# A change to a kernel

A Trainium2 kernel in raw Bass. Each change is traced through the code before it is run; then its result is given, and at the end why.

## The inputs

From the reference program:

~~~python
D_MODEL = 1024
BATCH = 1
SEQ = 512
DEPTH = 2
N_MIXERS = 2
N_NSA_LAYERS = (DEPTH + N_MIXERS - 1) // N_MIXERS
N_DIFF_LAYERS = DEPTH // N_MIXERS
REL_BUCKETS = 32
REL_MAX_DIST = 128
N_BIAS_MAPS = 16
NSA_HEADS = 16
NSA_GROUPS = 4
NSA_HPG = NSA_HEADS // NSA_GROUPS
NSA_HEAD_DIM = D_MODEL // NSA_HEADS
NSA_WIDTH = NSA_HEADS * NSA_HEAD_DIM
NSA_KV = NSA_GROUPS * NSA_HEAD_DIM
CMP_BLOCK = 32
CMP_STRIDE = 16
CMP_HIDDEN = 2 * NSA_HEAD_DIM
SEL_BLOCK = 64
SEL_TOPK = 8
WINDOW = 512
NSA_QBLOCK = 64
NSA_SPLIT_SIZES = [NSA_WIDTH] + [NSA_KV] * 6 + [3 * NSA_HEADS, NSA_WIDTH]
NSA_IN = sum(NSA_SPLIT_SIZES)
DIFF_HEADS = 8
DIFF_HALF = D_MODEL // (2 * DIFF_HEADS)
DIFF_VDIM = 2 * DIFF_HALF
DIFF_WIDTH = DIFF_HEADS * DIFF_VDIM
DIFF_IN = 4 * DIFF_WIDTH
DIFF_QBLOCK = 128
NEG = -1e30
BIG = 1e9
EPS = 1e-6
GRID_W = 64
NA_WIN_ROWS = 8
NA_WIN_COLS = 16
NA_HEADS = 16
NA_HEAD_DIM = D_MODEL // NA_HEADS
MLA_HEADS = 16
MLA_Q_RANK = 384
MLA_KV_RANK = 256
MLA_NOPE = 64
def setup_inputs(seed=0):
    out = dict(first_inputs(seed))
    for name, value in second_inputs(seed + 1).items():
        if name != "x":
            out[name + "_2"] = value
    return out
def setup_inputs(seed=0):
    import zlib
    import numpy as np
    out = dict(_drawn_inputs(seed))
    spreads = {}
    factors = {'diff_lambda_k1': 3.055,
     'diff_lambda_k2': 2.743,
     'norm_g_2': 6.584,
     'na_rpb_2': 8.0,
     'mla_q_norm_2': 8.0,
     'mla_kv_norm_2': 8.0,
     'ple_norm_2': 115.894}
    for name, (base, spread) in spreads.items():
        noise = np.random.default_rng([zlib.crc32(name.encode()), seed]).standard_normal(out[name].shape)
        drawn = base * np.exp(spread * noise) if base else spread * noise
        out[name] = __import__('jax').numpy.asarray(drawn.astype(out[name].dtype))
    for name, factor in factors.items():
        out[name] = (out[name] * factor).astype(out[name].dtype)
    return out
~~~

## The kernel

This version passes the check below. Parts that the changes do not touch are left out, as marked.

~~~python
from contextlib import ExitStack
import numpy as np
import concourse.bass as bass
from concourse import mybir
F32 = mybir.dt.float32
F32R = mybir.dt.float32r
ALU = mybir.AluOpType
ACT = mybir.ActivationFunctionType
AX = mybir.AxisListType.X
P = 128
D = 1024
T = 512
NT = T // P
# ... lines 14 to 19 left out
HEADS = 16
# ... lines 21 to 31 left out
RUNS = {}
N_UNITS = 0
N_BLOCKS = 0
def _run(name, blocks, nks, width, mode, k0=0, parts=None):
# ... lines 36 to 38 left out
    RUNS[name] = dict(name=name, blocks=blocks, nks=nks, width=width, mode=mode, k0=k0, parts=parts,
                      unit=N_UNITS, block=N_BLOCKS, taker=taker,
                      taken=sum(4 * r["parts"] for r in RUNS.values() if r["taker"] == taker),
# ... lines 42 to 76 left out
def _program(nc, A, out):
    with ExitStack() as ctx:
        def sb(name, cols, dt=F32):
            return ctx.enter_context(nc.sbuf_tensor(name, [P, cols], dt))
        def sem(name):
            return ctx.enter_context(nc.semaphore(name))
# ... lines 83 to 124 left out
        psum = ctx.enter_context(nc.psum_tensor("psum", [P, 8, 512], F32))
        def bank(n, width=512):
            return psum[:, n, 0:width]
        def at(off, width=512, lo=0, hi=P):
            return arena[lo:hi, bass.ds(off, width)] if not isinstance(off, int) else arena[lo:hi, off:off + width]
        QT, KT, V, Z = 0, 4096, 8192, 12288
        TAIL = 16384
        w_loaded = [sem(f"w_loaded{b}") for b in range(SLOTS)]
        w_high, w_ready = sem("w_high"), sem("w_ready")
        w_used = sem("w_used")
        bank_done = sem("bank_done")
        bank_free = {"act": sem("bank_free_act"), "dve": sem("bank_free_dve")}
# ... lines 137 to 141 left out
        def done(who, ins):
            own[who][1] += 1
            ins.then_inc(own[who][0], 1)
        def settle(who, eng):
            eng.wait_ge(own[who][0], own[who][1])
        split_hi = sem("split_hi")
        x_spilled, x_back = sem("x_spilled"), sem("x_back")
        block = ctx.enter_context(nc.Block())
# ... lines 150 to 181 left out
        na_flow = Flow("na", [(u, h, 2 * h + r, near_tiles[2 * h + r]) for u in range(HEADS // 2)
                              for h in range(2) for r in range(2)], 1, "na_k")
        mla_flow = Flow("mla", full_steps(HEADS // 2), 1)
# ... lines 185 to 215 left out
        chain_normed, chain_turned = sem("chain_normed"), sem("chain_turned")
# ... lines 217 to 220 left out
        ple_chains = (Chain(3, 12288, pre=5), Chain(5, 12288, pre=8))
        mla_chain, final_chain = Chain(4, 0, pre=6), Chain(6, 0, pre=9)
# ... lines 223 to 232 left out
        def _(sp):
            def unit(n):
# ... lines 235 to 241 left out
            for n in range(SLOTS, N_UNITS):
# ... lines 243 to 247 left out
                if n == RUNS["mla_out"]["unit"] + 1:
                    sp.wait_ge(mla_flow.scored, 2 * mla_flow.steps)
                unit(n)
            for t in range(NT):
                sp.wait_ge(chain_normed, final_chain.n + t + 1)
                sp.dma_start(out[t * P:(t + 1) * P, :], at(final_chain.xn + t * D, D)).then_inc(out_written, 16)
# ... lines 254 to 256 left out
        def split_high(act, n, part=0, parts=1):
# ... lines 258 to 263 left out
        def split_low(pool, n, part=None, parts=4):
            b = SLOT[n]
            pool.wait_ge(w_high, n + 1)
            c = slice(0, UNIT) if part is None else piece(part, parts)
            low = nc.gpsimd.tensor_tensor(w_lo[b][:, c], w_raw[b][:, c], w_hi[b][:, c].bitcast(F32), ALU.subtract)
            if part in (None, parts - 1):
                low.then_inc(w_ready, 1)
        def next_unit(run, i, a):
            return run["unit"] + len(run["nks"]) * (i if run["parts"] == run["blocks"] else 0) + a + 2
        def wait_bank(pe, run, i, j):
            other = "dve" if run["taker"] == "act" else "act"
            pe.wait_ge(bank_free[run["taker"]], run["taken"] + 4 * i + j + 1)
            pe.wait_ge(bank_free[other], run["others"] + j + 1)
# ... lines 277 to 279 left out
        def products(pe, run, i, a, j, banks=4, gated_by=None, between=None, base=0):
            w, nk, u = run["width"], run["nks"][a], len(run["nks"])
            wide = run["parts"] > run["blocks"]
            k0, first = run["k0"] + sum(run["nks"][:a]), 512 * i if wide else 0
            b = SLOT[run["unit"] + a + (0 if wide else u * i)]
            for k in range(nk):
                if between is not None and k == nk // 2:
                    between()
                if gated_by is not None and j == 0:
                    pe.wait_ge(gated_by.gated, gated_by.groups_until(k0 + k))
                for wl, ul in ((0, 1), (1, 0), (0, 0)):
                    ww = (w_lo if wl else w_hi)[b]
                    uu = u_lo if ul else u_hi
                    at_u = (k0 + k) * T
                    if gated_by is not None:
                        uu, at_u = split, at_u + (QL if ul else QH)
                    if wide:
                        uu, at_u = split, WIDE_FROM[run["name"]][ul] + k * T
                    c = k * w + first
                    if run["mode"] == "features":
                        rows = min(w, P)
                        lhs, rhs = ww[:, c + j * P:c + j * P + rows], uu[:, at_u:at_u + T]
                        dst = psum[0:rows, base + j, :]
                    else:
                        lhs, rhs = uu[:, at_u + j * P:at_u + (j + 1) * P], ww[:, c:c + min(w, 512)]
                        dst = bank(j, min(w, 512))
                    mm = nc.tensor.matmul(dst, lhs, rhs, start=(a == 0 and k == 0 and (wl, ul) == (0, 1)),
                                          stop=(a + 1 == u and k + 1 == nk and (wl, ul) == (0, 0)))
            return mm
        def project_tensor(pe, name, banks=4, gated_by=None, only=None, between=None, begun=False, base=0):
            run = RUNS[name]
            u = len(run["nks"])
            for i in only or range(run["parts"]):
                for a in range(1 if begun else 0, u):
                    pe.wait_ge(w_ready, run["unit"] + (0 if run["parts"] > run["blocks"] else u * i) + a + 1)
                    for j in range(banks):
                        if a == 0:
                            wait_bank(pe, run, i, j)
                        mm = products(pe, run, i, a, j, banks, gated_by,
                                      between.get((i, a, j)) if between else None, base=base)
                        if a + 1 == u:
                            mm.then_inc(bank_done, 4 // banks)
                    if a + 1 < u:
                        mm.then_inc(w_used, 1)
        def begin_last(pe, f):
            run = RUNS[f.last]
            pe.wait_ge(w_ready, run["unit"] + 3)
            for j in range(NT):
                mm = products(pe, run, 1, 0, j, base=4)
            mm.then_inc(w_used, 1)
        def last_keys(pe, f, j):
            run = RUNS[f.last]
            pe.wait_ge(w_ready, run["unit"] + 4)
            products(pe, run, 1, 1, j, base=4).then_inc(bank_done, 1)
        def last_taken(f, j):
            return 4 + RUNS[f.last]["taken"] + 4 + j + 1
        def last_keys_high(act, f, j):
            act.wait_ge(bank_done, 4 * (RUNS[f.last]["block"] + 1) + j + 1)
            at_ = KH + (4 + j) * T
            nc.scalar.activation(split[:, at_:at_ + T], bank(4 + j), ACT.Copy).then_inc(split_hi, 1)
        def last_keys_low(dve, f, nth, j):
            dve.wait_ge(split_hi, 4 * (nth + 1) + j + 1)
            hi_, lo_ = KH + (4 + j) * T, KL + (4 + j) * T
            nc.vector.tensor_tensor(split[:, lo_:lo_ + T], bank(4 + j), split[:, hi_:hi_ + T].bitcast(F32), ALU.subtract)\
                .then_inc(bank_free["dve"], 1)
# ... lines 345 to 350 left out
        def project_scalar(act, name, take=None, banks=4, halves=False, only=None, split_at=None):
            run = RUNS[name]
            wide = run["parts"] > run["blocks"]
            for i in only or range(run["parts"]):
                for a in range(len(run["nks"])):
                    if a + 1 == len(run["nks"]) and take:
                        for j in range(banks):
                            act.wait_ge(bank_done, 4 * (run["block"] + i) + (j + 1 if banks == 4 else 4))
                            if halves:
                                take(i, j).then_inc(split_hi, 1)
                            else:
                                take(i, j).then_inc(bank_free["act"], 4 // banks)
# ... lines 363 to 366 left out
        def last_z_scalar(act, name, take):
            run = RUNS[name]
            split_next(act, name, 1, 0)
            for j in range(NT):
# ... lines 371 to 373 left out
                act.wait_ge(bank_done, 4 * (run["block"] + 1) + j + 1)
                take(1, j).then_inc(bank_free["act"], 1)
        def project_vector(dve, name, take, banks=4, halves=False, only=None):
            run = RUNS[name]
            for i in only or range(run["parts"]):
                for j in range(banks):
                    dve.wait_ge(bank_done, 4 * (run["block"] + i) + (j + 1 if banks == 4 else 4))
                    take(i, j).then_inc(bank_free["dve"], 4 // banks if banks != 2 else 1 + 2 * j)
        def to_features(place, scale=1.0):
            def take(i, j):
                return nc.vector.tensor_scalar(at(place + j * T + i * 4 * T), bank(j), scale, None, ALU.mult)
            return take
        def to_tokens(place, row, width=512):
            def take(i, j):
                return nc.vector.tensor_scalar(at(place + j * row + i * 512, width), bank(j, width), 1.0, None, ALU.mult)
            return take
        def split_features_act(high, scale=1.0):
            def take(i, j):
                at_ = high + j * T + i * 4 * T
                return nc.scalar.activation(split[:, at_:at_ + T], bank(j), ACT.Copy, scale=scale)
            return take
        def split_features_dve(name, nth, high, low, scale=1.0):
            def take(i, j):
                nc.vector.wait_ge(split_hi, 4 * (nth + i) + j + 1)
                hi_, lo_ = high + j * T + i * 4 * T, low + j * T + i * 4 * T
                return nc.vector.scalar_tensor_tensor(out=split[:, lo_:lo_ + T], in0=bank(j), scalar=scale,
                                                      in1=split[:, hi_:hi_ + T].bitcast(F32), op0=ALU.mult, op1=ALU.subtract)
            return take
        def split_tokens_act(high):
            def take(i, j):
                at_ = high + j * D + i * 512
                return nc.scalar.activation(split[:, at_:at_ + 512], bank(j), ACT.Copy)
            return take
        def split_tokens_dve(nth, high, low):
            def take(i, j):
                nc.vector.wait_ge(split_hi, 4 * (nth + i) + j + 1)
                hi_, lo_ = high + j * D + i * 512, low + j * D + i * 512
                return nc.vector.scalar_tensor_tensor(out=split[:, lo_:lo_ + 512], in0=bank(j), scalar=1.0,
                                                      in1=split[:, hi_:hi_ + 512].bitcast(F32), op0=ALU.mult, op1=ALU.subtract)
# ... lines 413 to 422 left out
            def take(i, j):
                return nc.scalar.activation(place(0, i, j), bank_by_head(j), ACT.Copy)
            return take
        def split_heads_dve(nth, place):
            def take(i, j):
                nc.vector.wait_ge(split_hi, 4 * (nth + i) + j + 1)
                return nc.vector.tensor_tensor(place(1, i, j), bank_by_head(j), place(0, i, j).bitcast(F32), ALU.subtract)
# ... lines 430 to 439 left out
            def take(i, j):
                nc.vector.wait_ge(split_hi, 4 * (nth + i) + j + 1)
                q, w = ((lambda c: split[:, c:c + T])(part + (4 * i + j) * T) for part in (QH, QL))
                edge, middle = rotated(bank(j))
                nc.vector.scalar_tensor_tensor(out=w[:, P:T], in0=middle, scalar=0.125, in1=q[:, P:T].bitcast(F32),
                                               op0=ALU.mult, op1=ALU.subtract)
                return nc.vector.scalar_tensor_tensor(
                    out=w[:, 0:P].rearrange("p (s c) -> p s c", s=2), in0=edge, scalar=0.125,
                    in1=q[:, 0:P].rearrange("p (s c) -> p s c", s=2).bitcast(F32), op0=ALU.mult, op1=ALU.subtract)
# ... lines 449 to 457 left out
            def take(i, j):
                return nc.scalar.activation(at(place + j * T + i * 4 * T), bank(j), ACT.Silu)
# ... lines 460 to 475 left out
            return 4 + 2 * (t % 2) + h
        def turn_tile(pe, c, t):
            pe.wait_ge(chain_normed, c.n + t + 1)
            if t >= 2:
                pe.wait_ge(chain_low, c.two + 2 * (t - 1))
            for h in range(2):
                for k in range(4):
                    tr = nc.tensor.transpose(psum[:, turn_bank(t, h), k * P:(k + 1) * P],
# ... lines 484 to 489 stand in the diff
            for a, j, turning in order:
                pe.wait_ge(w_ready, run["unit"] + a + 1)
                if a == 0:
                    wait_bank(pe, run, 0, j)
                    pe.wait_ge(chain_low, c.two + 2 * (j + 1))
                mm = products(pe, run, 0, a, j, between=None if turning is None else lambda: turn_tile(pe, c, turning))
                if a == 0 and j == 3:
# ... lines 497 to 502 stand in the diff
                                 accum_out=stat_col(Y_LATE if i else Y_EARLY, j)).then_inc(chain_y_square, 1)
        def square_x(act, c, t):
            if c is first_chain:
                act.wait_ge(x_in[t], 16)
            elif c in ple_chains:
                act.wait_ge(bank_free["dve"], 4 + RUNS[("na_out", "mla_out")[ple_chains.index(c)]]["taken"] + 4 + t + 1)
            elif c.post is None:
                act.wait_ge(e_used, 8 * (c is final_chain) + 4 + 4 + t + 1)
            else:
                act.wait_ge(chain_summed, c.n - NT + t + 1)
            nc.scalar.activation(at((c.xn if c.post is None else Y) + t * D, D), x_tile(t, 0, D), ACT.Square, scale=1 / 32,
                                 accum_out=stat_col(X_SQUARE, t)).then_inc(chain_x_square, 1)
        def high_tile(act, c, t):
            for h in range(2):
                act.wait_ge(chain_turned, c.two + 2 * t + h + 1)
                nc.scalar.activation(turned_chunks(u_hi, t, h), bank(turn_bank(t, h)).rearrange("p (c t) -> p c t", c=4),
                                     ACT.Copy).then_inc(chain_high, 1)
        def split_next(act, name, i, a):
            split_high(act, next_unit(RUNS[name], i, a))
        def split_next_low(pool, name, i, a):
            split_low(pool, next_unit(RUNS[name], i, a))
        def chain_scalar(act, c, name):
            split_next(act, name, 0, 0)
            for j in range(NT):
                square_y(act, c, name, 0, j)
            split_next(act, name, 0, 1)
            split_next(act, name, 1, 0)
            square_y(act, c, name, 1, 0)
            square_x(act, c, 0)
# ... lines 532 to 574 left out
        def take_y(dve, c, i, j):
            dve.wait_ge(chain_y_square, c.y + 4 * i + j + 1)
            nc.vector.tensor_tensor(at(Y + j * D + i * 512), bank(j), gain[c.post % 2][:, i * 512:(i + 1) * 512], ALU.mult)\
                .then_inc(bank_free["dve"], 1)
        def add_y(dve, c, name, t):
            run = RUNS[name]
            dve.wait_ge(bank_free["dve"], 4 + run["taken"] + 4 + t + 1)
            dve.wait_ge(chain_y_rstd, c.n - NT + t + 1)
            nc.vector.scalar_tensor_tensor(out=x_tile(t, 0, D), in0=at(Y + t * D, D), scalar=stat_col(Y_RSTD, t),
                                           in1=x_tile(t, 0, D), op0=ALU.mult, op1=ALU.add).then_inc(chain_summed, 1)
        def norm_tile(dve, c, t):
            dve.wait_ge(chain_x_rstd, c.n + t + 1)
            nc.vector.scalar_tensor_tensor(out=at(c.xn + t * D, D), in0=x_tile(t, 0, D), scalar=stat_col(X_RSTD, t),
                                           in1=gain[c.pre % 2][:], op0=ALU.mult, op1=ALU.mult).then_inc(chain_normed, 1)
        def low_tile(dve, c, t):
            for h in range(2):
                dve.wait_ge(chain_high, c.two + 2 * t + h + 1)
                nc.vector.tensor_tensor(turned_chunks(u_lo, t, h), bank(turn_bank(t, h)).rearrange("p (c t) -> p c t", c=4),
                                        turned_chunks(u_hi, t, h).bitcast(F32), ALU.subtract).then_inc(chain_low, 1)
# ... lines 594 to 615 left out
        def begin(eng, f):
            run = RUNS[f.name + "_out"]
            eng.wait_ge(bank_free["dve"], 4 + run["taken"] - (4 if f.last else 0))
            eng.wait_ge(bank_free["act"], 4 + run["others"])
        def score_bank(i, m, n):
            return bank(2 * (i % 2) + m, n)
        def exps(act, f, i):
# ... lines 623 to 625 left out
            for m in range(2):
                act.wait_ge(f.taken, 2 * i + m + 1)
                nc.scalar.activation(p_map(f, i, m, n), p_map(f, i, m, n), ACT.Exp, scale=-1.0, bias=stat_of(neg_max, i, m),
                                     accum_out=stat_of(row_sum, i, m)).then_inc(f.exp, 1)
        def first_output(pe, f, j):
            run = RUNS[f.name + "_out"]
            pe.wait_ge(w_ready, run["unit"] + 1)
            pe.wait_ge(f.taken, 2 * (f.steps - 2 + j // 2) + j % 2 + 1)
            mm = products(pe, run, 0, 0, j, gated_by=f)
            if j == 3:
                mm.then_inc(w_used, 1)
        def load_strips(act, f, u):
            if u >= 2:
                act.wait_ge(f.taken, 2 * 4 * f.branches * (u - 1))
# ... lines 640 to 659 left out
        def diff_tensor(pe, f):
            def scores(i):
                u, _, qt, _ = f.list[i]
                n = keys(f, i)
                if i >= 2:
                    pe.wait_ge(f.taken, 2 * i - 2)
                for nth, (a, b) in enumerate(((QL, KH), (QH, KL), (QH, KH))):
                    for m in range(2):
                        lhs = split[64 * m:64 * m + 64, a + u * T + qt * P:a + u * T + qt * P + P]
                        rhs = split[64 * m:64 * m + 64, b + u * T:b + u * T + n]
                        mm = nc.tensor.matmul(score_bank(i, m, n), lhs, rhs, start=(nth == 0), stop=(nth == 2))
                        if nth == 2:
                            mm.then_inc(f.scored, 1)
            def turn(i):
                n = keys(f, i)
                pe.wait_ge(f.p, i + 1)
                if i < 2:
                    pe.wait_ge(bank_free["dve"], last_taken(f, i))
# ... lines 678 to 682 left out
            def values(d):
                u = f.list[2 * d][0]
                pe.wait_ge(f.low, 2 * d + 2)
                if d < 2:
                    pe.wait_ge(bank_free["dve"], last_taken(f, 2 + d))
                if d >= 2:
                    pe.wait_ge(head_out, d - 1)
                for r in range(2):
                    kts = f.list[2 * d + r][3]
                    for kt in kts:
                        pt = pt_cols(2 * d + r, 0, 0).start + kt * P
                        v = kt * D + u * P
                        for nth, (buf, a) in enumerate(((u_lo, VH), (u_hi, VL), (u_hi, VH))):
                            mm = nc.tensor.matmul(head_bank(d, r), buf[:, pt:pt + P], split[:, a + v:a + v + P],
                                                  start=(kt == 0 and nth == 0), stop=(kt == kts[-1] and nth == 2))
                mm.then_inc(f.pv, 1)
# ... lines 699 to 720 left out
        def diff_vector(dve, f):
            def score(i):
# ... lines 723 to 728 left out
                for m in range(2):
                    dve.wait_ge(f.scored, 2 * i + m + 1)
                    nc.vector.tensor_tensor_reduce(
                        out=p_map(f, i, m, n), in0=score_bank(i, m, n), in1=strip_of(u, m, n), scale=-1.0, scalar=BIG,
                        op0=ALU.add, op1=ALU.min, accum_out=stat_of(neg_max, i, m)).then_inc(f.taken, 1)
            def ratio(i):
# ... lines 735 to 737 left out
                nc.vector.scalar_tensor_tensor(out=stat_of(inv, i, 0), in0=stat_of(row_sum, i, 0), scalar=stat_of(inv, i, 1),
                                               in1=neg_lam[:, 0:1], op0=ALU.mult, op1=ALU.mult).then_inc(diff_scaled, 1)
# ... lines 740 to 846 left out
        N_PCT, N_VZ, N_CK, N_PC, N_REP, N_OUT = 16384, 18432, 20480, 20608, 20608, 22656
# ... lines 848 to 902 left out
        def pair_tensor(pe, f):
            B = f.branches
            def scores(i):
# ... lines 906 to 909 left out
                products = [score_products(f, i, m) for m in range(2)]
                for nth in range(3):
                    for m in range(2):
                        mm = nc.tensor.matmul(score_place(f, i, m), *products[m][nth], start=(nth == 0),
# ... lines 914 to 916 left out
            def rotary_scores(steps):
# ... lines 918 to 920 left out
                products = [(i, m, rotary_products(f, i, m)) for i in steps for m in range(2)]
                for nth in range(3):
                    for i, m, pairs in products:
                        mm = nc.tensor.matmul(score_place(f, i, m), *pairs[nth], start=False, stop=(nth == 2))
# ... lines 925 to 939 left out
            def values(d, m):
# ... lines 941 to 951 left out
                for kt in order:
                    a, b = (tiles.index(kt) if kt in tiles else None for tiles in (few, more))
                    dst = o.rearrange("p (r c) -> p r c", r=2) if kt in shared else o[:, P:2 * P] if a is None else o[:, 0:P]
                    for nth, buf in enumerate((u_lo, u_hi)):
                        mm = nc.tensor.matmul(dst, value_place(f, d, m, kt), pt_pair(buf, d, m, a, b),
# ... lines 957 to 959 left out
                if f is nsa_flow and br == 0:
                    j, kv = u % 4, 2 * (u // 4) + m
                    for place in (N_PC, N_PCT):
                        c = place + kv * T + 2 * h * P
                        mm = nc.tensor.matmul(o, split[:, N_VZ + (kv * 4 + j) * P:N_VZ + (kv * 4 + j + 1) * P],
# ... lines 965 to 1089 left out
        def pair_pool(pool, f):
# ... lines 1091 to 1097 left out
            def gate_out(g):
# ... lines 1099 to 1110 left out
                for o_, hi_, lo_ in places:
                    ins = nc.gpsimd.tensor_tensor(lo_, o_, hi_.bitcast(F32), ALU.subtract)
# ... lines 1113 to 1167 left out
        def setup_vector(dve):
            dve.sem_inc(bank_free["dve"], 4)
            dve.sem_inc(bank_free["act"], 4)
            dve.sem_inc(e_used, 4)
            nc.vector.memset(zero[:], 0.0)
            done("dve", nc.vector.memset(half_exp[:], -0.5))
        def setup_rows_vector(dve):
            dve.wait_ge(const_in, 16 * 3)
            for k in range(2):
                nc.vector.tensor_tensor_reduce(
                    out=at(ROWS + k * 64, 64), in0=at(LAMBDAS + 128 * k, 64), in1=at(LAMBDAS + 128 * k + 64, 64),
                    scale=1.0, scalar=0.0, op0=ALU.mult, op1=ALU.add, accum_out=neg_lam[:, k:k + 1]).then_inc(lam_sum, 1)
# ... lines 1180 to 1198 left out
        def compress_blocks_vector(dve):
            dve.wait_ge(cmp_in, 32)
            dve.wait_ge(bank_free["dve"], 4 + RUNS["nsa_k"]["taken"] + 4)
# ... lines 1202 to 1216 left out
        def compress_hidden_tensor(pe, a):
# ... lines 1218 to 1220 left out
            pe.wait_ge(w_ready, run["unit"] + 1)
            for o in range(16):
                for w in (w_lo, w_hi):
                    for side in range(2):
                        rows = slice(64 * side, 64 * side + 64)
                        c = X_PLACE[(16 * a + o) // 8] + o % 8 * 2 * PART
                        mm = nc.tensor.matmul(
                            bank(4 + side, 2 * PART), w[b][rows, o * P:(o + 1) * P], split[rows, c:c + 2 * PART],
                            start=(a == 0 and o == 0 and w is w_lo), stop=(a == 1 and o == 15 and w is w_hi))
            mm.then_inc(bank_done, 4)
            pe.sem_inc(bank_free["act"], 4)
        def compress_hidden_vector(dve):
# ... lines 1233 to 1236 left out
            dve.wait_ge(bank_done, 4 * RUNS["nsa_cmp1"]["block"] + 4)
# ... lines 1238 to 1240 left out
            for side in range(2):
                ins = nc.vector.tensor_tensor(hidden_of(side), bank(4 + side, PART), hidden_of(side), ALU.add)
# ... lines 1243 to 1253 left out
        def compress_heads_tensor(pe):
# ... lines 1255 to 1258 left out
            for g in range(4):
                mm = nc.tensor.matmul(psum[:, 7, g * 64:(g + 1) * 64], at(N_REP + g * P, P), w2_v, start=True, stop=True)
            mm.then_inc(cmp_kv, 1)
# ... lines 1262 to 1291 left out
        def gates_scalar(act):
            run = RUNS["nsa_gate"]
            act.sem_inc(bank_free["act"], 3)
            act.wait_ge(bank_done, 4 * run["block"] + 4)
            nc.scalar.activation(gates_of(), psum[0:GATES, 4, :], ACT.Sigmoid).then_inc(gates_done, 1)
        def gates_turned_scalar(act):
            act.wait_ge(gates_turned, 1)
            nc.scalar.activation(gate[:], bank(3, NT * GATES), ACT.Copy).then_inc(bank_free["act"], 1)
        def gates_tensor(pe):
            pe.wait_ge(gates_done, 1)
            pe.wait_ge(bank_free["dve"], RUNS["nsa_gate"]["others"] + 4)
# ... lines 1303 to 1306 left out
        def compress_scores_tensor(pe, gp, j):
            if (gp, j) == (0, 0):
                pe.wait_ge(cmp_kv_taken, 6)
                pe.wait_ge(bank_free["dve"], 4 + RUNS["nsa_q1"]["taken"] + 4)
                pe.wait_ge(gates_done, 1)
            for qt in range(NT):
                for nth, (q, low) in enumerate(((QL, 0), (QH, 1), (QH, 0))):
                    for half in range(2):
# ... lines 1315 to 1317 left out
                        mm = nc.tensor.matmul(psum[:, 4 + 2 * gp + half, o:o + 32], split[rows, a:a + P],
                                              split[rows, c:c + 32], start=(nth == 0), stop=(nth == 2))
                        if j == 3 and qt == NT - 1 and nth == 2:
                            mm.then_inc(cmp_s, 1)
# ... lines 1322 to 1327 left out
        def compress_softmax_vector(dve):
# ... lines 1329 to 1346 left out
            settle("dve", dve)
            g0 = gate[:].rearrange("p (t g j b) -> p g t j b", t=NT, g=4, j=4)[:, :, :, :, 0]
            by_tile = r.rearrange("p (g t j) -> p g t j", g=4, t=NT)
            dve.wait_ge(bank_free["act"], 4 + RUNS["nsa_gate"]["taken"] + 4)
            done("dve", nc.vector.tensor_tensor(by_tile, by_tile, g0, ALU.mult))
            settle("dve", dve)
            done("dve", nc.vector.memset(by_tile[0:CMP, :, 0, :], 0.0))
            settle("dve", dve)
            nc.vector.tensor_tensor(pc, pc, spread(N_MX + 64), ALU.mult).then_inc(cmp_shifted, 1)
# ... lines 1356 to 1366 left out
                nc.scalar.activation(split[:, N_PCT + g * T:N_PCT + (g + 1) * T], bank(4 + g), ACT.Copy).then_inc(cmp_pct_high, 1)
        def compress_turn_tensor(pe):
            pe.wait_ge(cmp_shifted, 2)
            for g in range(4):
                for qt in range(NT):
                    tr = nc.tensor.transpose(psum[:, 4 + g, qt * P:(qt + 1) * P], at(N_PC + g * T + qt * P, P), ident[:])
                tr.then_inc(cmp_pct, 1)
        p_in, p_hi, p_lo = sem("p_in"), sem("p_hi"), sem("p_lo")
        e_used, e_mul = sem("e_used"), sem("e_mul")
# ... lines 1376 to 1382 stand in the diff
                    wait_bank(pe, run, i, j)
                    products(pe, run, i, 0, j).then_inc(bank_done, 1)
                    if (i, j) in turning:
                        turn_tile(pe, c, turning[i, j])
        def load_p(act, nth):
            act.dma_start(at(PIN, 2 * T), A["p"][nth]).then_inc(p_in, 16)
        def residual_scalar(act, c, nth):
            name, proj = ("na_out", "mla_out")[nth], RUNS[f"ple{nth}_proj"]
            split_next(act, name, 0, 0)
            act.wait_ge(p_in, 16 * (nth + 1))
            nc.scalar.activation(split[:, PHI:PHI + 2 * T], at(PIN, 2 * T), ACT.Copy).then_inc(p_hi, 1)
            split_next(act, name, 0, 1)
            split_next(act, name, 1, 0)
            def take_p(i, j):
                act.wait_ge(bank_done, 4 * (proj["block"] + i) + j + 1)
                nc.scalar.activation(at(PP + j * D + i * 512), bank(j), ACT.Copy).then_inc(bank_free["act"], 1)
            square_x(act, c, 0)
            square_x(act, c, 1)
            square_x(act, c, 2)
            high_tile(act, c, 0)
            square_x(act, c, 3)
            split_next(act, name, 1, 1)
            take_p(0, 0)
            high_tile(act, c, 1)
            take_p(0, 1)
            take_p(0, 2)
            high_tile(act, c, 2)
# ... lines 1410 to 1415 left out
        def residual_vector(dve, c, nth):
            name = ("na_out", "mla_out")[nth]
            run = RUNS[name]
            def add_late(j):
                dve.wait_ge(bank_done, 4 * (run["block"] + 1) + j + 1)
                add_residual(1, j).then_inc(bank_free["dve"], 1)
            dve.wait_ge(x_back, (3 + nth) * 16 * NT)
            project_vector(dve, name, add_residual, only=(0,))
# ... lines 1424 to 1426 left out
            norm_tile(dve, c, 0)
            add_late(2)
            norm_tile(dve, c, 1)
            add_late(3)
            low_tile(dve, c, 0)
            norm_tile(dve, c, 2)
            low_tile(dve, c, 1)
            norm_tile(dve, c, 3)
            low_tile(dve, c, 2)
            low_tile(dve, c, 3)
        def residual_pool(pool, c, nth):
            n = RUNS[("na_out", "mla_out")[nth]]["unit"] + 2
            split_low(pool, n)
# ... lines 1440 to 1442 left out
            split_low(pool, n + 1)
            for part in range(4):
                split_low(pool, n + 2, part)
                if part == 1:
                    root_x(pool, c, 0)
            for t in (1, 2, 3):
                root_x(pool, c, t)
            split_low(pool, n + 3)
            split_low(pool, n + 4)
# ... lines 1452 to 1458 stand in the diff
            def take(i, j):
                act.wait_ge(bank_done, 4 * (run["block"] + i) + j + 1)
# ... lines 1461 to 1492 stand in the diff
            def take(i, j):
                dve.wait_ge(bank_free["act"], 4 + run["taken"] + 4 * i + j + 1)
                nc.vector.tensor_tensor(at(SIG + j * 512), at(SIG + j * 512), at(PP + j * D + i * 512), ALU.mult).then_inc(e_mul, 1)
                dve.wait_ge(e_mul, 8 * nth + 4 * i + j + 1)
                dst = x[:, j * D + i * 512:j * D + i * 512 + 512]
                nc.vector.tensor_tensor(dst, dst, at(SIG + j * 512), ALU.add).then_inc(e_used, 1)
            for j in range(NT):
# ... lines 1500 to 1522 stand in the diff
            split_low(pool, n + 1)
            if c is final_chain:
# ... lines 1525 to 1540 stand in the diff
        rope_in, rope_high = sem("rope_in"), sem("rope_high")
        MLA_SCALE = (64 + ROPE) ** -0.5
        def load_rope(act):
            act.wait_ge(chain_normed, mla_chain.n + NT)
            act.dma_start(gain[0][:], A["rope"]).then_inc(rope_in, 16)
        LATENT = ((0, Q_RANK), (Q_RANK, KV_RANK))
        L_SQUARE, L_MEAN, L_RSTD = 24, 32, 40
        lat_square, lat_mean, lat_rstd, lat_normed = (sem(f"lat_{n}") for n in ("square", "mean", "rstd", "normed"))
        lat_turned, lat_high, lat_low = (sem(f"lat_{n}") for n in ("turned", "high", "low"))
        def latent_squares(act):
            run = RUNS["mla_ckv"]
            for t in range(NT):
                act.wait_ge(bank_free["dve"], 4 + run["taken"] + t + 1)
# ... lines 1554 to 1556 left out
        def latent_roots(pool):
            pool.wait_ge(lat_square, 2 * NT)
            for s, (lo, n) in enumerate(LATENT):
                c = slice(L_MEAN + 4 * s, L_MEAN + 4 * s + 4)
                nc.gpsimd.tensor_scalar(stat[:, c], stat[:, L_SQUARE + 4 * s:L_SQUARE + 4 * s + 4], 1.0 / n, EPS, ALU.mult, ALU.add)\
# ... lines 1562 to 1565 left out
        def latent_scale(dve):
            wait_gain(dve, 7)
            dve.wait_ge(lat_rstd, 1)
            for t in range(NT):
                for s, (lo, n) in enumerate(LATENT):
                    nc.vector.scalar_tensor_tensor(
                        out=at(LXN + t * 640 + lo, n), in0=at(CQ + t * 640 + lo, n),
                        scalar=stat[:, L_RSTD + 4 * s + t:L_RSTD + 4 * s + t + 1], in1=gain[1][:, lo:lo + n],
                        op0=ALU.mult, op1=ALU.mult).then_inc(lat_normed, 1)
# ... lines 1575 to 1588 left out
            n = LATENT[s][1]
            return bank(turn_bank(t, s), n).rearrange("p (c t) -> p c t", t=P)
        def latent_high(act, t):
            for s in range(2):
                act.wait_ge(lat_turned, 2 * t + s + 1)
                nc.scalar.activation(latent_place(t, s, False), latent_bank(t, s), ACT.Copy).then_inc(lat_high, 1)
        def latent_low(dve, t):
            for s in range(2):
                dve.wait_ge(lat_high, 2 * t + s + 1)
# ... lines 1598 to 1611 stand in the diff
            dve.wait_ge(rope_high, 1)
            nc.vector.tensor_tensor(k_rope[1], at(QT), k_rope[0].bitcast(F32), ALU.subtract).then_inc(rope_high, 1)
        rope_q_hi, rope_q_lo = sem("rope_q_hi"), sem("rope_q_lo")
        def rope_sum(j):
            return u_free[:, (3 + j) * T:(4 + j) * T]
        def mla_q_scalar(act):
            run = RUNS["mla_q"]
            for i in range(2):
                for j in range(NT):
                    act.wait_ge(bank_done, 4 * (run["block"] + i) + j + 1)
                    at_ = QH + j * T + i * 4 * T
                    nc.scalar.activation(split[:, at_:at_ + T], bank(j), ACT.Copy, scale=MLA_SCALE).then_inc(split_hi, 1)
                split_next(act, "mla_q", i, 0)
            split_next(act, "mla_q", 2, 0)
# ... lines 1626 to 1628 left out
        def mla_q_vector(dve):
# ... lines 1630 to 1635 left out
            for i in range(4):
                for j in range(NT):
                    dve.wait_ge(bank_done, 4 * (run["block"] + i) + j + 1)
                    if i < 2:
                        halves(i, j).then_inc(bank_free["dve"], 1)
                    elif i == 2:
                        nc.vector.scalar_tensor_tensor(out=rope_sum(j), in0=bank(j), scalar=MLA_SCALE, in1=COS,
                                                       op0=ALU.mult, op1=ALU.mult).then_inc(bank_free["dve"], 1)
                    else:
                        if j:
                            dve.wait_ge(rope_high, 2 + j)
                        nc.vector.scalar_tensor_tensor(out=at(ROPE_TMP), in0=bank(j), scalar=MLA_SCALE, in1=SIN,
                                                       op0=ALU.mult, op1=ALU.mult).then_inc(bank_free["dve"], 1)
                        dve.wait_ge(bank_free["dve"], 4 + run["taken"] + 4 * i + j + 1)
                        nc.vector.tensor_tensor(rope_sum(j), rope_sum(j), at(ROPE_TMP), ALU.add).then_inc(rope_high, 1)
# ... lines 1651 to 1654 left out
        def _(pe):
# ... lines 1656 to 1658 left out
            project_turning(pe, first_chain, "nsa_v", HALF_BY_HALF)
            project_tensor(pe, "nsa_k")
            compress_hidden_tensor(pe, 0)
            project_tensor(pe, "nsa_q0")
            compress_hidden_tensor(pe, 1)
            project_tensor(pe, "nsa_q1", between={(0, 0, 2): lambda: compress_heads_tensor(pe)})
            project_tensor(pe, "nsa_gate", banks=1, base=4)
            project_tensor(pe, "nsa_z", only=(0,), between={(0, a, j): beside_first_z(pe, a, j) for a in range(2) for j in range(NT)})
            project_tensor(pe, "nsa_z", only=(1,), between={(1, 1, 2): lambda: compress_turn_tensor(pe)})
            pair_tensor(pe, nsa_flow)
            project_tensor(pe, "nsa_out", gated_by=nsa_flow, only=(0,), begun=True)
            project_tensor(pe, "nsa_out", gated_by=nsa_flow, only=(1,),
                           between={(1, 1, 3): lambda: turn_tile(pe, diff_chain, 0)})
            project_turning(pe, diff_chain, "diff_v", INTERLEAVED)
            project_tensor(pe, "diff_v", only=(1,))
            for name in ("diff_z", "diff_q"):
                project_tensor(pe, name)
            project_tensor(pe, "diff_k", only=(0,))
            begin_last(pe, diff_flow)
            begin(pe, diff_flow)
            diff_tensor(pe, diff_flow)
            project_tensor(pe, "diff_out", gated_by=diff_flow, only=(0,), begun=True)
            project_tensor(pe, "diff_out", gated_by=diff_flow, only=(1,), between={(1, 1, 3): lambda: turn_tile(pe, na_chain, 0)})
            project_turning(pe, na_chain, "na_v", INTERLEAVED)
            project_tensor(pe, "na_v", only=(1,))
            for name in ("na_z", "na_q"):
                project_tensor(pe, name)
            project_tensor(pe, "na_k", only=(0,))
            begin_last(pe, na_flow)
# ... lines 1688 to 1700 stand in the diff
            for name in ("mla_k", "mla_v", "mla_q"):
                project_tensor(pe, name)
# ... lines 1703 to 1710 stand in the diff
        def _(act):
            setup_scalar(act)
            first_scalar(act)
            load_gain(act, 1)
            load_compress(act)
            setup_rows_scalar(act)
            project_scalar(act, "nsa_v", split_heads_act(by_group), halves=True)
            project_scalar(act, "nsa_k", only=(0,))
            compress_blocks_scalar(act)
            project_scalar(act, "nsa_k", lambda i, j: nc.scalar.activation(split[:, KH + j * T:KH + (j + 1) * T], bank(j), ACT.Copy),
                           halves=True, only=(1,), split_at=0)
# ... lines 1722 to 1725 left out
            split_next(act, "nsa_q1", 0, 0)
            compress_heads_scalar(act)
            take_q1 = split_features_act(QH + 4 * T, 0.125)
            for j in range(NT):
                act.wait_ge(bank_done, 4 * RUNS["nsa_q1"]["block"] + j + 1)
                take_q1(0, j).then_inc(split_hi, 1)
                if j == 1:
                    split_next(act, "nsa_q1", 0, 1)
# ... lines 1734 to 1736 left out
            act.wait_ge(chain_normed, first_chain.n + NT)
# ... lines 1738 to 1743 left out
            act.wait_ge(nsa_flow.taken, 2 * nsa_flow.steps)
# ... lines 1745 to 1754 left out
            act.wait_ge(chain_normed, diff_chain.n + NT)
# ... lines 1756 to 1763 left out
            act.wait_ge(diff_flow.taken, 2 * diff_flow.steps)
# ... lines 1765 to 1775 left out
            act.wait_ge(chain_normed, na_chain.n + NT)
# ... lines 1777 to 1783 left out
            act.wait_ge(na_flow.taken, 2 * na_flow.steps)
            load_gain(act, 5)
            load_gain(act, 6)
            act.wait_ge(na_flow.gated, 2 * KC)
# ... lines 1788 to 1803 left out
            for j in range(NT):
                latent_high(act, j)
                act.wait_ge(bank_done, 4 * (RUNS["mla_z"]["block"] + 1) + j + 1)
                silu_x(1, j).then_inc(bank_free["act"], 1)
# ... lines 1808 to 1813 left out
            act.wait_ge(mla_flow.gated, 2 * KC)
# ... lines 1815 to 1926 left out
def _units(w, run):
    units = []
    for i in range(run["blocks"]):
        k = 0
        for nk in run["nks"]:
            part = w[k * P:(k + nk) * P, i * run["width"]:(i + 1) * run["width"]]
# ... lines 1933 to 1966 left out
    for name, run in RUNS.items():
# ... lines 1968 to 1998 left out
~~~

## The check

Each version is built for the chip and then run in the instruction-level simulator with its race detector on. The run must end, and the outputs must be finite and agree with the reference within bounds. A version can fail by a data race, a semaphore race, a deadlock, NaN or inf, wrong values, a read of memory that it has not written, or a refusal by the build. The simulator fills memory that was never written with NaN and refuses most reads of bytes that still belong to an earlier tile. The race detector takes semaphore waits and drains, with what follows from them, as order. Queue order serves between TensorE's matmuls and transposes, except in the row-tile case below; on another engine it does not order a compute instruction's write after an earlier compute instruction's read, whatever the distance. It also counts as data races, when nothing orders them, two engines on one PSUM bank and 32-partition quadrant, reads included; two matmuls from different row tiles of one tiling mode into one bank and quadrant; and two Pool instructions in which different Q7 cores both read or both write the same 16 partitions, the cores being counted from each operand's start partition. A wait on an engine's compute instruction covers its earlier compute instructions. Most reads of SBUF or PSUM bytes last written under another tensor's name are refused, padding included.

## Change 1, to the kernel above

~~~diff
--- before.py
+++ after.py
@@ -484,6 +484,7 @@
                                              at(c.xn + t * D + (4 * h + k) * P, P), ident[:])
                 tr.then_inc(chain_turned, 1)
         HALF_BY_HALF = ((0, 0, 2), (0, 1, 3), (0, 2, None), (0, 3, None), (1, 0, None), (1, 1, None), (1, 2, None), (1, 3, None))
+        TWO_TO_TURN = ((0, 0, 2), (0, 1, None), (0, 2, 3), (0, 3, None), (1, 0, None), (1, 1, None), (1, 2, None), (1, 3, None))
         INTERLEAVED = ((0, 0, 1), (0, 1, 2), (1, 0, 3), (0, 2, None), (0, 3, None), (1, 1, None), (1, 2, None), (1, 3, None))
         def project_turning(pe, c, name, order):
             run = RUNS[name]
@@ -497,6 +498,17 @@
                     mm.then_inc(w_used, 1)
                 if a == 1:
                     mm.then_inc(bank_done, 1)
+        def project_by_tile(pe, name, gated_by, between):
+            run = RUNS[name]
+            for j in range(NT):
+                for a in range(2):
+                    pe.wait_ge(w_ready, run["unit"] + 2 + a + 1)
+                    if a == 0:
+                        wait_bank(pe, run, 1, j)
+                    mm = products(pe, run, 1, a, j, gated_by=gated_by, between=between.get((a, j)))
+                    if a == 0 and j == 3:
+                        mm.then_inc(w_used, 1)
+                mm.then_inc(bank_done, 1)
         def square_y(act, c, name, i, j):
             act.wait_ge(bank_done, 4 * (RUNS[name]["block"] + i) + j + 1)
             nc.scalar.activation(at(c.xn + j * D + i * 512, 512), bank(j), ACT.Square, scale=1 / 32,
@@ -1376,7 +1388,7 @@
         def ple_tensor(pe, c, nth):
             run = RUNS[f"ple{nth}_proj"]
             pe.wait_ge(p_lo, nth + 1)
-            turning = {(0, 0): 1, (0, 2): 2, (1, 0): 3}
+            turning = {(0, 0): 0, (0, 1): 1, (0, 3): 2, (1, 1): 3}
             for i in range(2):
                 pe.wait_ge(w_ready, run["unit"] + 1)
                 for j in range(NT):
@@ -1452,7 +1464,7 @@
         def gate_tensor(pe, c, name, chain):
             pe.wait_ge(chain_low, c.two + 2 * NT)
             project_tensor(pe, name, only=(0,))
-            project_tensor(pe, name, only=(1,), between=chain and {(1, 1, 3): lambda: turn_tile(pe, chain, 0)})
+            project_by_tile(pe, name, None, {(0, 2): lambda: turn_tile(pe, chain, 0), (0, 3): lambda: turn_tile(pe, chain, 1)} if chain else {})
         def gate_scalar(act, c, nth):
             name = f"ple{nth}_gate"
             run = RUNS[name]
@@ -1461,32 +1473,29 @@
                 act.wait_ge(e_used, 8 * nth + 4 * i + j + 1)
                 nc.scalar.activation(at(SIG + j * 512), bank(j), ACT.Sigmoid).then_inc(bank_free["act"], 1)
             split_next(act, name, 0, 0)
-            for j in range(NT):
+            take(0, 0)
+            split_next(act, name, 0, 1)
+            for j in range(1, NT):
                 take(0, j)
-            split_next(act, name, 0, 1)
+            take(1, 0)
             if c is final_chain:
-                take(1, 0)
-                take(1, 1)
                 square_x(act, c, 0)
-                take(1, 2)
-                square_x(act, c, 1)
-                take(1, 3)
-                square_x(act, c, 2)
-                square_x(act, c, 3)
+                for j in range(1, NT):
+                    take(1, j)
+                    square_x(act, c, j)
                 return
             split_next(act, name, 1, 0)
-            take(1, 0)
+            square_x(act, c, 0)
             take(1, 1)
-            square_x(act, c, 0)
+            high_tile(act, c, 0)
+            square_x(act, c, 1)
             take(1, 2)
-            square_x(act, c, 1)
-            high_tile(act, c, 0)
+            high_tile(act, c, 1)
+            square_x(act, c, 2)
             take(1, 3)
+            high_tile(act, c, 2)
+            square_x(act, c, 3)
             split_next(act, name, 1, 1)
-            square_x(act, c, 2)
-            high_tile(act, c, 1)
-            square_x(act, c, 3)
-            high_tile(act, c, 2)
             high_tile(act, c, 3)
         def gate_vector(dve, c, nth):
             run = RUNS[f"ple{nth}_gate"]
@@ -1500,23 +1509,14 @@
                 take(0, j)
             wait_gain(dve, c.pre)
             take(1, 0)
-            take(1, 1)
             norm_tile(dve, c, 0)
-            take(1, 2)
-            if c is final_chain:
-                norm_tile(dve, c, 1)
-                take(1, 3)
-                norm_tile(dve, c, 2)
-                norm_tile(dve, c, 3)
-                return
-            low_tile(dve, c, 0)
-            norm_tile(dve, c, 1)
-            take(1, 3)
-            low_tile(dve, c, 1)
-            norm_tile(dve, c, 2)
-            norm_tile(dve, c, 3)
-            low_tile(dve, c, 2)
-            low_tile(dve, c, 3)
+            for j in range(1, NT):
+                take(1, j)
+                if c is not final_chain:
+                    low_tile(dve, c, j - 1)
+                norm_tile(dve, c, j)
+            if c is not final_chain:
+                low_tile(dve, c, 3)
         def gate_pool(pool, c, nth):
             n = RUNS[f"ple{nth}_gate"]["unit"] + 2
             split_low(pool, n)
@@ -1525,16 +1525,17 @@
                 for t in range(NT):
                     root_x(pool, c, t)
                 return
-            for part in range(4):
-                split_low(pool, n + 2, part)
             root_x(pool, c, 0)
+            pool.wait_ge(chain_normed, c.n + 1)
+            split_low(pool, n + 2, 0)
+            split_low(pool, n + 2, 1)
             root_x(pool, c, 1)
-            split_low(pool, n + 3, 0)
-            split_low(pool, n + 3, 1)
+            pool.wait_ge(chain_normed, c.n + 2)
+            split_low(pool, n + 2, 2)
+            split_low(pool, n + 2, 3)
             root_x(pool, c, 2)
             root_x(pool, c, 3)
-            split_low(pool, n + 3, 2)
-            split_low(pool, n + 3, 3)
+            split_low(pool, n + 3)
         COS, SIN = gain[0][:, 0:T], gain[0][:, T:2 * T]
         ROPE_TMP = 6 * KC * T
         assert ROPE_TMP + T <= ARENA
@@ -1598,14 +1599,12 @@
                 nc.vector.tensor_tensor(latent_place(t, s, True), latent_bank(t, s), latent_place(t, s, False).bitcast(F32), ALU.subtract)\
                     .then_inc(lat_low, 1)
         def mla_rope_vector(dve):
+            dve.sem_inc(bank_free["dve"], 4)
             dve.wait_ge(rope_in, 16)
-            def take(i, j):
-                if j == 0:
-                    return nc.vector.tensor_tensor(at(ROPE_TMP), bank(0), COS, ALU.mult)
-                return nc.vector.tensor_tensor(at(QT), bank(1), SIN, ALU.mult)
-            project_vector(dve, "mla_rope", take, banks=2)
-            run = RUNS["mla_rope"]
-            dve.wait_ge(bank_free["dve"], 4 + run["taken"] + 4)
+            dve.wait_ge(bank_done, 4 * RUNS["mla_rope"]["block"] + 4)
+            done("dve", nc.vector.tensor_tensor(at(ROPE_TMP), bank(4), COS, ALU.mult))
+            done("dve", nc.vector.tensor_tensor(at(QT), bank(5), SIN, ALU.mult))
+            settle("dve", dve)
             done("dve", nc.vector.tensor_tensor(at(QT), at(QT), at(ROPE_TMP), ALU.add))
             settle("dve", dve)
             nc.vector.tensor_scalar(k_rope[0], at(QT), 1.0, None, ALU.mult).then_inc(rope_high, 1)
@@ -1688,13 +1687,12 @@
             begin(pe, na_flow)
             pair_tensor(pe, na_flow)
             project_tensor(pe, "na_out", gated_by=na_flow, only=(0,), begun=True)
-            project_tensor(pe, "na_out", gated_by=na_flow, only=(1,),
-                           between={(1, 1, 3): lambda: turn_tile(pe, ple_chains[0], 0)})
+            project_tensor(pe, "na_out", gated_by=na_flow, only=(1,))
             ple_tensor(pe, ple_chains[0], 0)
             gate_tensor(pe, ple_chains[0], "ple0_gate", mla_chain)
-            project_turning(pe, mla_chain, "mla_cq", INTERLEAVED)
+            project_turning(pe, mla_chain, "mla_cq", TWO_TO_TURN)
             project_tensor(pe, "mla_ckv")
-            project_tensor(pe, "mla_rope", banks=2)
+            project_tensor(pe, "mla_rope", banks=2, base=4)
             project_tensor(pe, "mla_z", only=(0,))
             project_tensor(pe, "mla_z", only=(1,), between={(1, 1, j): (lambda j: lambda: latent_turn(pe, j))(j) for j in range(NT)})
             pe.wait_ge(lat_low, 2 * NT)
@@ -1703,8 +1701,7 @@
             begin(pe, mla_flow)
             pair_tensor(pe, mla_flow)
             project_tensor(pe, "mla_out", gated_by=mla_flow, only=(0,), begun=True)
-            project_tensor(pe, "mla_out", gated_by=mla_flow, only=(1,),
-                           between={(1, 1, 3): lambda: turn_tile(pe, ple_chains[1], 0)})
+            project_tensor(pe, "mla_out", gated_by=mla_flow, only=(1,))
             ple_tensor(pe, ple_chains[1], 1)
             gate_tensor(pe, ple_chains[1], "ple1_gate", None)
         @block.scalar
~~~

### Trace

1. The hunks in order.
 - `TWO_TO_TURN`: `mla_cq` turns tiles 2 and 3.
 - `project_by_tile`: block 1 runs tile by tile and holds two weight units; it touches banks 0-3, `w_ready`, `w_used`, `bank_done`.
 - `ple_tensor`: turns tiles 0-3 at (0,0), (0,1), (0,3), (1,1).
 - `gate_tensor`: block 1 by tile, turning tiles 0 and 1 at (0,2) and (0,3).
 - `gate_scalar`, `gate_vector`, `gate_pool`: new orders of takes, squares, norms and weight splits.
 - `mla_rope_vector`: early `sem_inc(bank_free["dve"], 4)`, reads banks 4 and 5.
 - PE block: tile 0 no longer turned in `na_out`/`mla_out`; rope uses `base=4`.

2. `ple_tensor`, first trip. `products(0,0)` is followed by `turn_tile(0)`, which waits `chain_normed >= c.n+1`. Vector's `norm_tile(0)` needs only `na_out` tiles already issued. Turn 2 after (0,3) waits for low tile 0; its high half stands before `take_p(0,0)`. Turn 3 after (1,1) waits for low tile 1. (1,0) and (1,1) need `take_p(0,0)` and `take_p(0,1)`, and neither act line stands behind turn 3. No cycle appears in the printed lines.

3. Do the new `high_tile` writes overwrite `u_hi` while the gate still reads it? The gate output is by tokens: `lhs` is `uu[:, at_u + j*P ...]`, so tile 0 columns serve only j = 0. Turn 0 sits in the middle of (a,j) = (0,2), after both halves of j = 0 and j = 1. Turn 1 is in (0,3), after j = 1. `chain_turned` comes from a later PE instruction and covers those reads; MATMULs complete in program order. Closed.

4. `project_by_tile` indices. The waits are `run["unit"]+2+a+1`, units U+2 and U+3 for gate unit U. The first `products` of a bank has `start` at a = 0, k = 0, and a = 1 finishes it. `w_used` increments at a = 0, j = 3, when unit U+2 has its last reader. `bank_done` increments four times. Counts agree, but U+2 is now released only after three whole tiles plus the first half of the fourth; U+3 is released later still.

5. `mla_cq` with `TWO_TO_TURN`. (0,0) waits for low 0 and turns tile 2; (0,2) waits `chain_low >= two+6`, low tile 2, and turns tile 3; (0,3) waits for 8. Banks 4-7 follow `turn_bank`. This order is consistent in itself.

6. `gate_scalar` when `c` is `mla_chain`: after the block 0 takes and `take(1,0)` come `split_next(act, name, 1, 0)` and then `square_x(act, c, 0)`. `next_unit(run,1,0)` = U + 2·1 + 0 + 2 = U+4. Which slot can U+4 have, and when is it free? `SLOTS` and the waits in `split_high` are in lines left out, so the space must bound the count.

7. Bytes per partition from printed extents. `compress_hidden_tensor` reads 16·128 = 2048 columns of one slot, so raw, high and low take 3·8192 = 24576 bytes per slot. The arena is at least `ROPE_TMP + T` = 24576+512 = 25088 columns (KC = 8), 100352 bytes. `u_hi` and `u_lo` take 32768; two gains 8192; `x` 4·1024 columns, 16384. Without slots this is 157696. Two slots make 206848. Three make 231424, above even the full 229376 of 224 KiB; the Trainium skill's SBUF page gives about 208 KiB, 212992, as usable. If `x` were an alias inside another tensor, three would still be 215040, over 212992. So two slots are indicated, as far as those tensors are separate.

8. With two slots, U+2 and U+3 must sit in different ones, since each tile uses both. U+4 takes one of them. Its high half overwrites `w_hi[b]`, which PE reads until (0,3) or (1,3). The passing order fits: there a = 0 ran over all four tiles before the first `bank_done`, so the split of U+4 before `take(1,0)` could finish.

9. Walk the new order. PE does j = 0 and j = 1, then enters (0,2) and at k = 2 of 4 calls `turn_tile(pe, mla_chain, 0)`, waiting `chain_normed >= n+1`. Vector has done `take(1,0)` and stands in `norm_tile(0)` on `chain_x_rstd`. Pool stands in `root_x(0)`, which needs the square of tile 0. Act finished `take(1,0)` and stands in the split of U+4, which needs U+2 (or U+3) released, after (0,3). PE cannot reach (0,3). PE → vector → pool → act → PE: a cycle. Is square 0 available elsewhere? `square_x` stands only after that split on act. Nothing printed opens the cycle.

10. The earlier split of U+3 after `take(0,0)`: PE finishes block 0 without further takes, as its four banks were free at entry. U+1 is released there, so this one closes. Pool's `split_low` of U+4 moved behind `root_x(0)`, but act's half did not.

11. Rope. `project_turning` waited for all eight `chain_low`, so banks 4 and 5 are free of the chain. `sem_inc(bank_free["dve"], 4)` is a sequencer operation, which the PSUM page says may fire when earlier engine work is only dispatched. `latent_squares` waits `4 + ckv.taken + t + 1` on the same semaphore; a wait for t = 3 could be met by this increment before the last take lands, unless a left-out wait separates them. The vector order is left out, so this remains a possible semaphore race, and it comes later than the gate. The final chain has no turning in its gate, so step 9 does not recur there.

12. Weighing: the cycle in `ple0_gate` follows on every schedule once there are two slots, and is reached before the rope. The rope increment is possible and second. The forecast is a hang in `ple0_gate`; the uncertainty is the unseen slot count and release wait.

Verdict before the run: it deadlocks (chance of passing: 27 in 100).

### Result

The version failed with a semaphore race.

~~~text
SemaphoreRace: DVE (I-15785) increments semaphore 108:bank_free_dve from 104 to 108 and is not ordered after Activation (I-11698)'s wait for it >= 101, which can be met by DVE (I-15778) (incremented it to 101) and also by this update: on hardware the wait may pass after either.
~~~

## Trying a fix

Step 11 found it. The early sem_inc(bank_free["dve"], 4) is the 104 to 108 update; the 101 wait is likely latent_squares at t = 0. The sem_inc needs a wait for 4 + RUNS["mla_rope"]["taken"], here 104, to order it after the increments counted.

~~~diff
--- before.py
+++ after.py
@@ -1600,4 +1600,5 @@
                     .then_inc(lat_low, 1)
         def mla_rope_vector(dve):
+            dve.wait_ge(bank_free["dve"], 4 + RUNS["mla_rope"]["taken"])
             dve.sem_inc(bank_free["dve"], 4)
             dve.wait_ge(rope_in, 16)
~~~

The wait at 104 is met by the four mla_ckv takes alone, so the sem_inc follows every increment that waits for 101 to 104 can count. It needs nothing later from the tensor engine, so no cycle arises, and mla_z still finds 105 to 108. The risk is a hidden second fault: banks 4 and 5 no longer signal their reads, and latent_turn is likely covered only through lat_normed. The ple1 gate order also remains untested. Chance of passing: 77 in 100.

The patched version passed the check.

The patched version passed, so the added wait cures the race; it was not run on a chip. The change's early release is kept: it still comes before the `rope_in` and `bank_done` waits, and gives up only its freedom to precede the last earlier take. The reads of banks 4 and 5 still raise the vector engine's own semaphore through `done`; what they no longer raise is `bank_free["dve"]`. That four `mla_ckv` takes supply the counts, and that `lat_normed` covers banks 4 and 5, rest on left-out lines. No hunk was tested alone.

## Why change 1 failed

The rule that decides the case is on the Trainium skill's PSUM page: a sequencer-only increment may fire once earlier engine work is dispatched, while an increment attached to the engine instruction, or to a drain, marks completion. Before the change `project_vector` waited for `bank_done`, and its two takes carried the counts through `.then_inc`. A chip would be exposed too: Activation could square latent columns not yet written. No chip run shows it.

The trace in hindsight. Step 11 held the cause, naming the `sem_inc`, the `latent_squares` wait and the dispatch rule, but called it merely possible, and step 12 ranked it second. Its example, t = 3, is exposed in the same way as the reported wait, which fits t = 0.

The false finding is the cycle of step 9, which step 12 said follows on every schedule once there are two slots. The patched version keeps all those lines and passes, so that cycle does not occur. It rested on step 7: "so raw, high and low take 3·8192 = 24576 bytes per slot". Separate storage for the three was assumed. The printed `tensor_tensor(w_lo[b][:, c], w_raw[b][:, c], w_hi[b][:, c]...)` is elementwise and permits the low part to overwrite the raw. At 16384 bytes per slot, three slots make 157696 + 49152 = 206848, below 212992. That sharing is not shown either, but it leaves two slots unproved, and a deadlock resting on them could not outrank the increment.

To carry over. For a `sem_inc` on a semaphore that another engine waits on, check each wait that does not count it: the `sem_inc` must be ordered after that wait, or after the increments which that wait counts. A wait by the issuing engine for the full earlier count, as here, is one way to get the second order. A deadlock deduced from a slot count needs that count proved, in-place buffers included.
